# A change to a kernel

A Trainium2 kernel in Tile. Each change is traced through the code before it is run; then its result is given, and at the end why.

## The inputs

From the reference program:

~~~python
D_MODEL = 1024
BATCH = 1
SEQ = 128
DEPTH = 1
DEC_BATCH = 1
DEC_SEQ = 512
PAST_LEN = 128
GRID_W = 64
HEAD_DIM = 64
RW_HEADS = 8
RW_WIDTH = RW_HEADS * HEAD_DIM
NA_HEADS = 8
NA_WIDTH = NA_HEADS * HEAD_DIM
LORA_DECAY = 64
LORA_ICLR = 64
LORA_GATE = 128
NA_ROWS = 8
NA_COLS = 16
NA_QCOLS = 16
NA_KCOLS = 32
Q_BLOCK = 128
FF_HIDDEN = -(-8 * D_MODEL // (3 * 256)) * 256
RW_COLS = 3 * RW_WIDTH + 2 * LORA_DECAY + 2 * LORA_ICLR + LORA_GATE
NA_IN_COLS = 3 * NA_WIDTH
IN_COLS = RW_COLS + NA_IN_COLS + 2 * D_MODEL
RW_SPLITS = (RW_WIDTH, 2 * RW_WIDTH, 3 * RW_WIDTH,
             3 * RW_WIDTH + 2 * LORA_DECAY,
             3 * RW_WIDTH + 2 * LORA_DECAY + 2 * LORA_ICLR)
IN_SPLITS = (RW_COLS, RW_COLS + NA_IN_COLS, RW_COLS + NA_IN_COLS + D_MODEL)
RMS_EPS = 1e-6
GN_EPS = 64e-5
L2_EPS = 1e-12
NEG_INF = -1e30
kernel_name = "hybrid_rwkv7_natten_prefix_step"
~~~

The reference program's inputs, by name, type and shape:

~~~text
x_prompt: float32 [1, 128, 1024]
x_sample: float32 [1, 512, 1024]
state_rwkv: float32 [1, 1, 2, 8, 64, 64]
cache_na_k: float32 [1, 1, 128, 8, 64]
cache_na_v: float32 [1, 1, 128, 8, 64]
c: float32 [1, 1024]
c_ctx: float32 [1024]
norm1_g: float32 [1, 1024]
norm2_g: float32 [1, 1024]
w_ada: float32 [1, 1024, 6144]
b_ada: float32 [1, 6144]
w_in: float32 [1, 1024, 5504]
shift_mu: float32 [1, 2, 1920]
rw_w0: float32 [1, 2, 512]
rw_w_up: float32 [1, 2, 64, 512]
rw_a0: float32 [1, 2, 512]
rw_a_up: float32 [1, 2, 64, 512]
rw_g_up: float32 [1, 128, 512]
rw_k_k: float32 [1, 512]
rw_k_a: float32 [1, 512]
rw_r_k: float32 [1, 8, 64]
rw_ln_g: float32 [1, 512]
rw_ln_b: float32 [1, 512]
na_q_g: float32 [1, 64]
na_k_g: float32 [1, 64]
na_rpb: float32 [1, 8, 15, 31]
w_o_rwkv: float32 [1, 512, 1024]
w_o_na: float32 [1, 512, 1024]
w_out: float32 [1, 1024, 1024]
ffn_w1: float32 [1, 1024, 2816]
ffn_w3: float32 [1, 1024, 2816]
ffn_w2: float32 [1, 2816, 1024]
~~~

## The kernel

This version passes the check below. Parts that the changes do not touch are left out, as marked.

~~~python
from contextlib import ExitStack
import concourse.bass as bass
import concourse.tile as tile
from concourse import mybir
from concourse._compat import with_exitstack
F32 = mybir.dt.float32
F32R = mybir.dt.float32r
AF = mybir.ActivationFunctionType
ALU = mybir.AluOpType
PSUM = bass.MemoryType.PSUM
DRAM = bass.MemoryType.DRAM
P = 128
NT = 640
NS = 512
H2 = 320
DEC_C = 0.6065306597126334
NFT = 22
WST = 2
ADA = 6
XB, WAB, FA = 4, 8, 2
START = {mybir.EngineType.PE}
TCARGS = dict(schedule_with_timeline_sim=True)
PRM = dict(
    order=("l0 l1 k0 r0 v0 l2 g0 g1 g2 k1 g3 r1 g4 g5 v1 g6 g7 k2 r2 g8 g9 v2 g10 g11 k3 r3 g12 g13 v3 g15 g14 a0 a1 a2 "
     "a3 b0 b1 b2 b3"),
    plan=(
        "22.0 0.0 2.0 4.0",
        ("0.0.0 2.0.0 2.0.1 10.0.0 2.0.1 2.0.1 2.0.1 2.0.1 2.0.1 2.0.0 10.0.0 2.0.0 2.0.0 10.0.0 2.0.0 "
         "2.0.0 2.0.0 10.0.0 2.0.0 2.0.0 2.0.0 2.0.0 2.0.0 2.0.0 2.0.0 2.0.0 2.0.0 2.0.0 2.0.0 2.0.0 "
# ... lines 30 to 48 stand in the diff
        ("10.3 0.0 5.1 5.2 0.0 5.1 5.2 0.0 5.1 5.2 0.0 5.1 5.2 0.0 5.1 5.2 0.0 5.1 5.2 0.0 5.1 5.2 0.0 "
         "6.1 8.2 6.0"),
        "2 0 6 6 6 4 4 5 2 0 5 1 1 0 0"),
    qp=((0, 0, 7, 6, 7), (2, 5, 4, 4, 3, 2, 5, 3, 1)), ada=2, pa=1, pd=0,
    lw=(0, 0, 0, 0, 0, 2, 2, 2, 2, 2, 2, 2, 2, 2, 2, 2),
    n2=("48:A0S0 60:A1S1R0X0 72:A2S2R1X1 74:R2T0 76:U0X2H0J0 86:T1U1H1J1 89:W0 94:T2U2H2J2W1 104:F2G2 108:A3 "
     "120:W2S3A4R3W3S4X3R4X4 186:T3U3H3J3 198:T4U4H4J4 206:K0D1M0D3D2P2D4K1K2Q2V0K3N0 222:K5K7K6K8M2P3K4Q3V2N2"),
    te="dddddddd", pf=2, se="pddd", oe="d", w0="s3 s1 s2 s4 ha la hb lb",
    wf=(
        "P1 p Q1 -hc -hd -lc",
        "u -ld P4 Q4 M1",
        ">s3 V1 N1 g >s1",
        "z >s2 >ha M3",
        "v V3 N3 >s4 >la",
        "w >hb >lb",
        ""),
    wt=(
        "<x -hc <h p -hd -lc <m",
        "u -ld <i <o",
        ">s3 g >s1",
        "z >s2 >ha",
        "v >s4 >la",
        "w >hb >lb",
        ""),
    fp=(6, 12, 18), h2e="dpddddpddd", x0e="a", ze="aa", y2=1, y1=0, sc=3, sr=3, sp=1, mg=1.915, h1=0.952,
    h2=0.91, jobs=((2, 9, 28), (2, 9, 28), (2, 9, 28), (2, 8, 28)),
    mds=((4, 12), (4, 12), (4, 12), (4, 12)), bud=((1.8, 0.8), (1.3, 1.8)), off=6, tk=2, h3=1,
    h4=1.07, g1=2, km="dddddddd", kb="ddpd", ma="d", yo="pppd", r0="pd", rl=(0, 0, 0), lh=(0, 0, 1, 1),
    wl="dddddddddppppppppppppppppppppppdddpdddd", nu=9, lg=14, jo=(2, 0, 1), na=(
        "6.0.12.0.1 6.0.12.0.0 6.0.12.0.0 0.0.18.0.2 6.0.12.0.0 6.0.12.0.2 6.0.12.0.0 6.0.12.0.2 6.0.12.0.0 6.0.12.0.2 "
        "6.0.12.1.0 6.1.12.1.2 6.2.12.2.0 6.1.12.0.2 6.2.12.2.0 6.2.12.2.2 6.3.14.2.0 0.0.20.2.2.2 6.2.14.2.0 "
        "0.0.20.0.0 6.5.18.2.0 10.0.10.0.0"))
MANUAL = {mybir.EngineType.PE}
FIRST = {mybir.EngineType.PE, mybir.EngineType.Pool, mybir.EngineType.DVE, mybir.EngineType.Activation}
CO = {}
_o = 0
for _n, _w in (("mu0", 15), ("mu1", 15), ("w0", 8), ("a0", 8), ("kk", 4), ("ka", 4), ("rk", 4),
               ("lg", 4), ("lb", 4), ("qg", 1), ("kg", 1), ("n1", 8), ("n2", 8), ("bada", 48),
               ("c", 16)):
    CO[_n] = _o
    _o += _w
NCOL = _o
KO = {}
_o = 0
for _n, _w in (("ident", 128), ("blkj", 128), ("blk1", 128), ("strict", 64), ("incl", 64),
               ("blk2", 2), ("sel", 2), ("scan", 640), ("nam", 96)):
    KO[_n] = _o
    _o += _w
NCONST = _o
def V(ap, dims, off=0):
    return bass.AP(ap.tensor, ap.offset + off, [list(ap.ap[0])] + [list(d) for d in dims])
@with_exitstack
def body(ctx: ExitStack, tc: tile.TileContext, xs, xp, cols, consts, w_ada, b_row, w_rw, w_qkv,
         w_o, w_out, w13, w2, lup, stt, ck, cv, rpbp, kgrow,
         y_p, y_s, o_st, o_k, o_v):
    nc = tc.nc
    pe, act, dve, pool, sp = nc.tensor, nc.scalar, nc.vector, nc.gpsimd, nc.sync
    def open_pool(stack, name, bufs=1, space=None):
        if space is None:
            return stack.enter_context(tc.tile_pool(name=name, bufs=bufs, reuse_waits="tile"))
        return stack.enter_context(tc.tile_pool(name=name, bufs=bufs, reuse_waits="tile", space=space))
    def right_pool(stack, name):
        return stack.enter_context(tc.tile_pool(name=name, bufs=1, reuse_waits="tile", side="right"))
    cp = open_pool(ctx, "cp")
    hstack = ExitStack()
    right_pool(ctx, "edge").tile([P, 56], F32, name="edge")
    hp = right_pool(hstack, "hp")
    wpool, rot = [], []
    def weights(st, *bufs):
        wpool.append((open_pool(st, nm("wp")),) + bufs)
    dp = open_pool(ctx, "dp", space=DRAM)
    cn = [0]
    def nm(s):
        cn[0] += 1
        return f"{s}_{cn[0]}"
    K = cp.tile([P, KO["nam"]], F32, name="K")
    C = cp.tile([P, NCOL], F32, name="C")
    sp.dma_start(C, cols)
    def kc(n, w, rows=slice(0, P)):
        return K[rows, KO[n]:KO[n] + w]
# ... lines 129 to 134 left out
    def wdma(src, home=None):
        if len(rot) > 1 and home is None:
            rot.append(rot.pop(0))
        pl, nst, nhl = (rot if home is None else wpool)[-1 if home is None else home] if rot else wpool[-1]
        st = pl.tile([P, 1024], F32, tag="wst", bufs=nst, name=nm("wst"))
# ... lines 140 to 152 left out
    def wcast(w, eng=None):
# ... lines 154 to 156 left out
        if eng is pool:
            act.activation(lo[:, :n], st[:, :n], AF.Copy, scale=-1.0)
            pool.dma_start(lo[:, :n].bitcast(F32), st[:, :n], accum_op=ALU.add)
        act.copy(hi[:, :n], st[:, :n])
        if eng is not pool:
# ... lines 162 to 169 left out
    def wload(src, eng=None):
        return wcast(wdma(src), eng)
    def eng_of(c):
        return dve if c == "d" else pool
    def split(hi, lo, src, eng=dve):
        act.copy(hi, src)
        eng.tensor_tensor(out=lo, in0=src, in1=hi.bitcast(F32), op=ALU.subtract)
    def feat_gen(ps, chunk, act_hl, nk, t0, t1, width=128, wcol=0, k0=0):
# ... lines 178 to 211 left out
    def ada_mm(ps, w, kt, n=512, c0=0):
# ... lines 213 to 217 left out
    def rms_rstd(pl, ssq, n, scale, eps, bufs=2):
# ... lines 219 to 234 left out
    def tok_gen(pss, pp, lhs_hl, chunks, kts, toks, tag="acc", bufs=5, tail=1, keep=None, eng=None, late=()):
# ... lines 236 to 239 left out
        ws, n0 = [] if keep is None else keep, len(chunks) - tail
        for ci, src in enumerate(chunks):
            ws.append(src if isinstance(src, (tuple, list)) else wload(src, eng))
# ... lines 243 to 281 left out
        return hp.tile([P, 2, NT], F32R, tag=f"hp{i}{j}", bufs=1, name=f"{n}{i}{j}")
# ... lines 283 to 295 left out
    nf = open_pool(nstack, "nf")
    nk_t = lambda n, shape: nf.tile(shape, F32, tag="nk5", bufs=1, name=nm(n))
# ... lines 298 to 328 left out
    def norm_x(i):
        xn = tok_norm(sb, xt[i])
        for q in range(2):
# ... lines 332 to 334 left out
            (act.copy if q else dve.tensor_copy)(xT[:, 4 * q:4 * q + 4, i * 128:(i + 1) * 128],
                                                 V(ps[:, :], [[128, 4], [1, 128]]))
    def mod_part(k0, n, c0):
# ... lines 338 to 350 left out
        for g, (a, b) in enumerate(((0, 512), (512, NT))):
# ... lines 352 to 363 left out
    with s0:
        with tc.manual_schedule(engines=START):
# ... lines 366 to 386 left out
            for i, n in enumerate(PRM["qp"][0]):
# ... lines 388 to 394 left out
            for n in PRM["qp"][1]:
# ... lines 396 to 402 left out
    kp = right_pool(hs, "kp")
# ... lines 404 to 412 left out
        return kp.tile([P, 643], F32, tag="pre", bufs=4, name=nm("pre"))[:, :NT]
    def p65_t():
        return kp.tile([P, 10, 65], F32, tag="P65", bufs=2, name=nm("P65"))
    def kk_t():
        return kp.tile([P, NT], F32, tag="kk", bufs=1, name=nm("kk"))
    def bv_t():
        return kp.tile([P, NT], F32, tag="bv", bufs=2, name=nm("bv"))
# ... lines 420 to 427 left out
    def beside(gen, budget):
        a = d = 0
        while a < budget[0] and d < budget[1]:
# ... lines 431 to 433 left out
            else:
                c = next(gen, None)
                if c is None:
                    return
            a, d = a + c[0], d + c[1]
    def proj_gen(ci, out, ps_, usb, utag, ubufs, w):
# ... lines 440 to 444 left out
        later(lambda: act.copy(U[:, 1:321], ps0[:, :H2]))
        ps1 = ps_()
        yield from feat_gen(ps1, w, (hh, hl), 8, H2, NT)
        def u_out():
            act.copy(U[:, 321:513], ps1[:, 0:192])
            act.copy(U[:, 514:642], ps1[:, 192:320])
# ... lines 451 to 474 left out
    def gate2_gen(i, w, ps_, gsb, gtag):
        dst = trw_d[i] if i < 8 else tna_d[i - 8]
        ps = [ps_(), None]
        for kts in ((0, 1), (2, 3), (4, 5), (6, 7)):
            for hf, (a, b) in enumerate(halves):
                if ps[hf] is None:
                    ps[hf] = ps_()
                for kt in kts:
                    for n, (u, x) in enumerate(((w[0], hh), (w[0], hl), (w[1], hh))):
# ... lines 484 to 492 left out
        for hf, (a, b) in enumerate(halves):
# ... lines 494 to 501 left out
    def prep_dma(ct, S, upw, eng=sp):
        S.upw = upw
        eng.dma_start(upw[:, 0:512], lup[ct, :, 0:512])
        S.gup = kp.tile([P, 128], F32, tag="gup", bufs=2, name=nm("gup"))
        eng.dma_start(S.gup, lup[ct, :, 512:640])
    def prep_cast(S):
        upw = S.upw
        S.uh = kp.tile([P, 4, 128], F32R, tag="uh", bufs=1, name=nm("uh"))
        S.ul = UL
        act.copy(V(S.uh[:, 0, :], [[1, 512]]), upw[:, 0:512])
# ... lines 512 to 515 left out
    def parts(ct, k):
        return ((0, 320), (320, NT)) if ct and PRM[k] else ((0, NT),)
    def prep_a(ct, S, tpps, mid=None):
        S.Dt = kp.tile([P, 2, 10], F32, tag="Dt", bufs=2, name=nm("Dt"))
        S.P65 = [None, None]
        S.pre = []
        S.BK = []
# ... lines 523 to 540 left out
        for (a, b) in parts(ct, "pa"):
            act.activation(sqt[:, a:b], kt_[:, a:b], AF.Square, scale=col("kk", ct))
        yield 2, 0
        ps = tpps()
# ... lines 545 to 554 left out
        for (a, b) in parts(ct, "pa"):
            act.copy(V(sqt, [[64, (b - a) // 64], [1, 64]], a), V(rk[:, :], [[1, (b - a) // 64], [0, 64]], a // 64))
# ... lines 557 to 562 left out
        S.kk = kk = kk_t()
# ... lines 564 to 568 left out
        for d in range(2):
# ... lines 570 to 573 left out
            dve.tensor_scalar(out=tw, in0=tw, scalar1=0.5, scalar2=0.5, op0=ALU.mult, op1=ALU.add)
            yield 0, 0.5
            for (a, b) in parts(ct, "pd"):
                dve.tensor_tensor_scan(tw[:, a:b], K[:, KO["scan"] + a:KO["scan"] + b], tw[:, a:b], 0.0,
                                       op0=ALU.mult, op1=ALU.add)
                yield 0, 1.6 * (b - a) / 640
            S.P65[d] = P65 = p65_t()
            pool.memset(P65[:, :, 0:1], 1.0)
            for (a, b) in parts(ct, "pa"):
                act.activation(P65[:, a // 64:b // 64, 1:65], V(tw, [[64, (b - a) // 64], [1, 64]], a), AF.Exp,
                               scale=-DEC_C)
                yield 0.9 * (b - a) / 640, 0
            act.copy(S.Dt[:, d, :], P65[:, :, 64])
            for (a, b) in parts(ct, "pa"):
                act.activation(tw[:, a:b], tw[:, a:b], AF.Exp, scale=DEC_C)
                yield 0.9 * (b - a) / 640, 0
            if mid and not d:
                yield from mid()
    def prep_b(ct, S, d):
        S.NK = [nk_t("NK", [P, 2, NT])]
        yield from prep_nk(ct, S, d)
        yield from prep_bk(ct, S, d)
    def prep_nk(ct, S, d):
        ta, NK = S.pre[d][1], S.NK[-1]
        for (a, b) in parts(ct, "pa"):
            act.activation(NK[:, 1, a:b], ta[:, a:b], AF.Identity, scale=dcol(dhka, ct), bias=dcol(dka1, ct))
            yield 0.9 * (b - a) / 640, 0
        dve.scalar_tensor_tensor(out=c64(NK[:, 0, :]), in0=c64(ta), scalar=1.0,
                                 in1=c64(S.kk[:, :], d), op0=ALU.add, op1=ALU.mult)
        yield 0, 1.0
        for (a, b) in parts(ct, "pd"):
            n = (b - a) // 64
            dve.tensor_tensor(out=V(NK[:, 1, :], [[64, n], [1, 64]], a), in0=V(NK[:, 1, :], [[64, n], [1, 64]], a),
                              in1=V(kt_[:, :], [[-64, n], [-1, 64]], 639 - a) if d else
                              V(kt_[:, :], [[64, n], [1, 64]], a), op=ALU.mult)
            yield 0, 0.9 * (b - a) / 640
    def prep_bk(ct, S, d):
        Pin, NK = S.pre[d][0], S.NK.pop(0)
        BK = V(f5()[:, :], [[128, 10], [64, 2], [1, 64]])
        S.BK.append(BK)
        dve.scalar_tensor_tensor(out=BK[:, :, 0, :], in0=c64(NK[:, 0, :]), scalar=-0.5, in1=c64(Pin),
                                 op0=ALU.mult, op1=ALU.mult)
        yield 0, 1.3
        eng = eng_of(PRM["km"][2 * ct + d])
        eng.tensor_tensor(out=BK[:, :, 1, :], in0=c64(NK[:, 1, :]), in1=c64(Pin), op=ALU.mult)
        yield 0, 0.8 if eng is dve else 0
        if d == 0:
            S.bv = bv_t()
            for (a, b) in parts(ct, "pa"):
# ... lines 623 to 631 stand in the diff
            rr, ro = slice(64 * d, 64 * d + 64), slice(64 - 64 * d, 128 - 64 * d)
            act.copy(LX[i][d][rr, :], lg_[rr, :])
            dve.tensor_tensor(out=LX[i][d][ro, :], in0=lg_[rr, :], in1=LX[i][d][rr, :].bitcast(F32),
                              op=ALU.subtract)
        if i == 2:
            later(lambda: act.activation(lg_, lg_, AF.Tanh, scale=0.5), (0.8, 0), 15)
            later(lambda: dve.tensor_scalar(out=lg_, in0=lg_, scalar1=0.5, scalar2=0.5, op0=ALU.mult, op1=ALU.add),
                  (0, 0.5), 20)
            return
        if i == 0:
            later(lambda: act.activation(lg_, lg_, AF.Tanh), (0.8, 0), 15)
        for d in range(2):
            later(lambda d=d: two(d), (0.8, 0.8), 20 + 6 * d)
    def some(n):
        for _ in range(n):
            if not next(fill, False):
                break
    def unit(g, e):
        i, eng = int(g[1:]), eng_of(e)
        if g[0] in "ab":
            return 48 if g[0] == "a" else 36, lambda: merge_load(g[0], i), \
                lambda w: merge_cast(g[0], i, w, eng), lambda w: merge_gen(g[0], i, w)
        if g[0] == "g":
            return 48, lambda: wdma(w_rw[15 + i]), lambda w: wcast(w, eng), \
                lambda w: (gate2_gen if i == PRM["lg"] else gate_gen)(i, w, flps, sb, gtag[-1])
        ci, dst = {"k": (4 + i, kt_), "r": (i, rt_), "v": (8 + i, vp0), "l": (12 + i, lg_)}[g[0]]
        return 48, lambda: wdma(w_rw[ci]), lambda w: wcast(w, eng), \
            lambda w: proj_gen(ci, dst, flps, sb, "U", len(gtag), w) if g[0] != "l" else lora_gen(i, w)
    marks = {None, "M0"}
    wait = {f"k{c}": f"M{c - 1}" for c in range(1, 4)}
    wait.update({f"{x}{c}": f"{y}{c - 1}" for c in range(1, 4) for x, y in ("rR", "vI")})
    wait.update({f"a{i}": "A3" for i in range(2, 4)})
    wait.update({f"b{i}": "O2" for i in range(4)})
    done = set()
    def stream(order):
        us = [unit(*ge) for ge in zip(order, PRM["wl"])]
        ds, ws = [us[0][1]()], []
        def cast(i):
            if len(ws) == i < len(us):
                ws.append(us[i][2](ds[i]))
        cast(0)
        ds.append(us[1][1]())
        yield True
        for i, g in enumerate(order):
            while wait.get(g) not in marks:
                yield False
            n, f = us[i][0], us[i][3]
            cast(i)
            it = f(ws[i])
# ... lines 681 to 695 left out
    def need(*gs):
        while not done.issuperset(gs):
            assert next(fill), gs
        tick(99)
    with s1:
# ... lines 701 to 720 left out
        with s1a:
            for b, dst, gcol in ((0, qT, dcol(dqg)), (1, kT, col("kg"))):
                pss = tok_block(pp, (hh, hl), blkch(b), list(range(8)), range(5)) if b else psq
                if b == 0:
# ... lines 725 to 731 left out
                    act.copy(kcT, V(pst[:, :], [[128, 4], [1, 128]]))
                for i in range(5):
                    qr = tb.tile([P, 512], F32, tag="qr", bufs=5, name=nm("qr"))
                    act.copy(qr, pss[i])
                    sq = tb.tile([P, 512], F32, tag="sq", bufs=2, name=nm("sq"))
                    act.activation(sq, qr, AF.Square)
                    ssq = tb.tile([P, 8], F32, tag="ssq", bufs=2, name=nm("ssq"))
                    dve.tensor_reduce(out=ssq, in_=V(sq[:, :], [[64, 8], [1, 64]]),
# ... lines 740 to 768 left out
            fill = stream(PRM["order"].split())
# ... lines 770 to 772 left out
            for i in range(5):
                if i < 4:
                    vt = tb.tile([P, 512], F32, tag="vt", bufs=2, name=nm("vt"))
                    act.copy(vt, pss[i])
                    sp.dma_start(vn_d[i * 128:(i + 1) * 128, :], vt)
                else:
                    act.copy(vpr, pss[i])
# ... lines 780 to 787 left out
        with ExitStack() as s1b:
# ... lines 789 to 797 left out
            def na_l(k):
# ... lines 799 to 812 left out
                for hd, (L, m) in enumerate(ls):
# ... lines 814 to 832 left out
            def na_t(k):
                ps = [pt_() for _ in range(2)]
                for (L, m), pst in zip(blk[k], ps):
# ... lines 836 to 838 left out
                for (L, m), pst in zip(blk[k], ps):
                    w = L.shape[1]
                    pts.append(tb.tile([P, 384], F32, tag="PT", bufs=4, name=nm("PT"))[:, :w])
                    act.copy(pts[-1], pst[:, :w])
                blk[k] = pts
            def na_o(k):
                ft, j = divmod(k, 5)
                if j == 0:
                    on[ft] = [tb.tile([P, NT], F32R, tag=f"on{i}", bufs=1, name=nm("on")) for i in range(2)]
                pso = pp.tile([P, 512], F32, tag="po", bufs=1, name=nm("po"))
                vts = (*vch[j], cvt) if j < 4 else (vpr,)
                for c, vt in enumerate(vts):
# ... lines 851 to 856 left out
                else:
                    split(on[ft][0][:, 512:640], on[ft][1][:, 512:640], pso[:, :128])
                    for t, t_d in zip(on[ft], o_d):
# ... lines 860 to 864 left out
            def ada_w(g, kt):
                ws = [tb.tile([P, 1024], F32, tag="wa", bufs=2, name=nm("wa")), f5()[:, 0:1024]]
                for i, w in enumerate(ws):
# ... lines 868 to 894 left out
            def prep_0():
                need("l0", "l1", "k0")
                S.NK = [nk_t("NK", [P, 2, NT])]
# ... lines 898 to 902 left out
            off[0] = PRM["off"]
            with tc.manual_schedule(engines=FIRST):
                for k, step in enumerate(PRM["na"].split()):
# ... lines 906 to 933 left out
                need(*PRM["order"].split()[:PRM["nu"]])
            gtag.pop()
    with ExitStack() as s3:
# ... lines 937 to 939 left out
        Nt = sb.tile([P, 64, 20], F32, name="Nt")
# ... lines 941 to 953 left out
        def inv_sqrt_bcast(sqt, scale, eps, ps_):
# ... lines 955 to 959 left out
            r = kp.tile([P, 10], F32, tag="r10", bufs=2, name=nm("r10"))
            dve.tensor_scalar(out=r, in0=ps[:, :10], scalar1=scale, scalar2=eps, op0=ALU.mult,
                              op1=ALU.add)
            pool.tensor_tensor(out=r, in0=r, in1=mhalf[:, :10], op=ALU.pow)
            yield
            yield
            act.copy(c64(sqt), V(r[:, :], [[1, 10], [0, 64]]))
            yield
            pa, pb = ps_(), ps_()
            for i in range(5):
                o = pa[:, i * 128:(i + 1) * 128] if i < 4 else pb[:, :128]
                pe.transpose(o, sqt[:, i * 128:(i + 1) * 128], ident)
            yield
            return pa, pb
        def line(sl, d):
            return sl + (0 if d == 0 else 12 if sl < 8 else 2)
        def bonus(ct, S):
            dve.scalar_tensor_tensor(out=S.bv, in0=S.bv, scalar=dcol(dhrk, ct), in1=rt_,
                                     op0=ALU.mult, op1=ALU.mult)
            yield
            for hf in range(2):
                hs_ = slice(hf * H2, (hf + 1) * H2)
                ps = wps()
                pe.matmul(ps[:, :H2], kc("blk1", 128), S.bv[:, hs_], start=True, stop=True)
                yield
                dve.tensor_tensor(out=S.bv[:, hs_], in0=ps[:, :H2], in1=v[:, hs_], op=ALU.mult)
                yield
            marks.add(f"R{ct}")
        def akr(S, d):
            c = slice(10 * d, 10 * d + 10)
            for h in range(2):
                rr = hrows[h]
                dve.tensor_tensor(out=AG[rr, c, h, :], in0=c64(S.kk[rr, :], d), in1=S.P65[d][rr, :, 0:64], op=ALU.mult)
        def r_(S, d, eng):
            eng.tensor_tensor(out=R_[:, 10 * d:10 * d + 10, :], in0=c64(rt_[:, :], d), in1=S.P65[d][:, :, 1:65],
                              op=ALU.mult)
        parts8 = ((0, 8), (12, 20), (8, 12))
        def sq(t, n):
            return V(t[:, :], [[64, n], [1, 64]])
        def n_job(S, *parts):
            ps = [wps() for _ in parts]
            for i in range(parts[0][1] - parts[0][0]):
                for bk in range(2):
                    for (l0, _), t in zip(parts, ps):
                        l = l0 + i
                        for h in range(2):
                            own, r0 = hrows[h], 64 * (h ^ l // 10) + 32 * bk
                            pe.matmul(t[r0:r0 + 32, 64 * i:64 * i + 64],
# ... lines 1008 to 1015 stand in the diff
            pv = wps()
            pg, pr = wps(), (wps(), wps())
            for l in range(l0, l1):
                if l0 == 0:
                    turn(pv, l, 0)
                if l0 > 8:
                    flip(pv, l, f0)
                o_ = slice(64 * (l - l0), 64 * (l - l0) + 64)
                b, k = (S.BK[l // 10][:, l % 10, i, :] for i in range(2))
                for h in range(2):
                    pe.matmul(pg[hrows[1 - h], o_], k[hrows[h], :], AG[hrows[h], l, h, :], start=True, stop=True)
                for x, i in ((b, 0), (k, 1)):
                    for h in range(2):
                        pe.matmul(pr[h][hrows[h ^ i], o_], x[hrows[h], :], R_[hrows[h], l, :],
                                  start=True, stop=True)
            if l0 == 8:
                for l in range(f0, l1):
                    flip(pv, l, f0)
            ls = slice(l0, l1)
            if l0 == 0:
                v_out(pv, 0, 8, 0)
            else:
                v_out(pv, f0, l1 - f0)
            def masks():
                for h in range(2):
                    oth = hrows[1 - h]
                    dve.tensor_tensor(out=AG[oth, ls, h, :], in0=sq(pg, n)[oth],
                                      in1=V(K[oth, :], [[0, n], [1, 64]], KO["strict"]), op=ALU.mult)
                for h in range(2):
                    dve.tensor_tensor(out=TG[:, ls, h, 1, :], in0=sq(pr[h], n),
                                      in1=V(K[:, :], [[0, n], [1, 64]], KO["incl"]), op=ALU.mult)
            return masks
        def v_job(S, l0, l1):
            if l0 != 8:
                return
            pv = wps()
            for l in range(8, 10):
                turn(pv, l, 8)
            v_out(pv, 8, 2, 0)
        def turn(pv, l, l0):
            for h in range(2):
                pe.matmul(pv[hrows[h], 64 * (l - l0):64 * (l - l0) + 64], v[hrows[h], 64 * l:64 * l + 64],
                          idh(h), start=True, stop=True)
        def v_out(pv, l0, n, x=1):
            for h in range(2):
                act.copy(ZV[hrows[1 - h], l0:l0 + n, h, :], sq(pv, n)[hrows[h ^ x]])
        def flip(pv, l, l0):
            for h in range(2):
                oth = hrows[1 - h]
                pe.matmul(pv[oth, 64 * (l - l0):64 * (l - l0) + 64], J2[oth, :], ZV[oth, 19 - l, h, :],
                          start=True, stop=True)
        def t_job(S, l0, l1):
            n = l1 - l0
            pt = wps(), wps()
            for l in range(l0, l1):
                o_ = slice(64 * (l - l0), 64 * (l - l0) + 64)
                for i in range(2):
                    for h in range(2):
                        pe.matmul(pt[h][hrows[h ^ i], o_], S.BK[l // 10][hrows[h], l % 10, i, :], idh(h),
                                  start=True, stop=True)
            for h in range(2):
                act.copy(TG[:, l0:l1, h, 0, :], sq(pt[h], n))
        def st_load(ct, h, eng):
            eng.dma_start(V(ZV[hrows[h], 0, h, :], [[12 * 128, 2], [1, 64]]), stt[hrows[h], ct, :, :])
        def main(ct, S):
            for h in range(2):
                if ct:
                    st_load(ct, h, sp)
                pool.memset(ZV[hrows[h], 8:11:2, h, :], 0.0)
# ... lines 1085 to 1095 stand in the diff
            dve.transpose(RL, V(Nt[:, 0, :], [[20, 32], [1, 32]]))
            for b in (16, 8, 4, 2, 1):
                pool.memset(V(RL[:, 0, :], [[66 * b, 16 // b], [32, b], [1, b]], b), 0.0)
            pool.memset(V(RL[:, 0, :], [[33, 32]]), 1.0)
            yield 2.5
# ... lines 1101 to 1109 stand in the diff
                        dst = V(RL[:, s + 1, :], [[32, n]], j)
                        dve.scalar_tensor_tensor(out=dst, in0=x, scalar=RL[:, s, j:j + 1], in1=dst,
                                                 op0=ALU.mult, op1=ALU.add)
                elif n <= PRM["sr"]:
                    x = RL[:, s, 0:s]
                    for i in range(s + 1, 32):
                        dst = RL[:, i, 0:s]
                        dve.scalar_tensor_tensor(out=dst, in0=x, scalar=RL[:, i, s:s + 1], in1=dst,
                                                 op0=ALU.mult, op1=ALU.add)
                else:
                    cuts = (0, n // 2, n) if PRM["sp"] else (0, n)
                    todo = []
                    for (a, b) in zip(cuts, cuts[1:]):
                        prv = V(pr[:, :], [[s, b - a], [1, s]], 128 if a else 0)
                        dve.tensor_tensor(out=prv, in0=V(RL[:, s + 1 + a, :], [[32, b - a], [0, s]], s),
                                          in1=V(RL[:, s, :], [[0, b - a], [1, s]]), op=ALU.mult)
# ... lines 1126 to 1131 stand in the diff
                    masks.pop(0)()
                if s in (29, 30) and stores:
                    act.dma_start(*stores.pop(0))
                if s in jobs:
                    for f in (v_job, t_job):
                        f(S, *jobs[s])
                    masks.append(g_job(S, *jobs[s]))
                yield
            RT = V(f5()[:, :], [[32, 32], [1, 32]])
            dve.transpose(RT, V(RL[:, 0, :], [[1, 32], [32, 32]]))
            T = V(f5()[:, :], [[32, 32], [1, 32]])
            dve.transpose(T, RL)
            for f in masks:
                f()
            Hs = nk_t("Hs", [P, 40, 32])
            lohi = [(slice(64 * h, 64 * h + 32), slice(64 * h + 32, 64 * h + 64)) for h in range(2)]
            yield 2
            phs = [wps(), wps()]
            for p in range(10):
                for g in range(2):
                    for x, (lo_, _) in enumerate(lohi):
                        pe.matmul(phs[g][lohi[x ^ g][1], p * 32:(p + 1) * 32], V(Nt[lo_, 32, :], [[20, 32]], 10 * g + p),
                                  V(RT[lo_, 0, :], [[32, 32]], 10 * g + p), start=True, stop=True)
            for g in range(2):
                gs = slice(10 * g, 10 * g + 10)
                for x in range(2):
                    act.copy(Hs[lohi[x][1], gs, :], V(phs[g][lohi[x ^ g][1], :], [[32, 10], [1, 32]]))
                for x in range(2):
                    for (src, dst, c_) in zip(lohi[x], lohi[x ^ g], (0, 32)):
                        dve.tensor_copy(Rt[dst, gs, c_:c_ + 32], V(T[src, 0, :], [[1, 10], [32, 32]], 10 * g))
                yield 1.5 * PRM["mg"]
            prs = [wps(), wps()]
            for p in range(10):
                for g in range(2):
                    for x, (_, hi_) in enumerate(lohi):
                        pe.matmul(prs[g][lohi[x ^ g][0], p * 32:(p + 1) * 32], Hs[hi_, 10 * g + p, :],
                                  V(T[hi_, 0, :], [[32, 32]], 10 * g + p), start=True, stop=True)
            for g in range(2):
                gs = slice(10 * g, 10 * g + 10)
                for x in range(2):
                    (dve.tensor_copy if x else act.copy)(Rt[lohi[x][0], gs, 32:64],
                                                         V(prs[g][lohi[x][0], :], [[32, 10], [1, 32]]))
            yield 0.5 * PRM["mg"]
        def carry(ct, S, last):
            Dt = S.Dt
            S.y = y = out_t()
            zf = sb.tile([P, 2, 64], F32, tag="zf", bufs=1, name=nm("zf"))
            Y = [wps(), wps()]
            begun, back = [], []
            def y_out(i):
                a, n = ((0, 512), (512, 128))[i]
                for h in range(2):
                    act.copy(y[hrows[h], a:a + n], Y[i][hrows[1 - h], 0:n])
# ... lines 1185 to 1189 left out
            def once(t, h):
                first = not any(b is t and i == h for b, i in begun)
# ... lines 1192 to 1196 left out
            for s in range(8):
# ... lines 1198 to 1200 left out
                for g, (sl, d, l) in enumerate(items):
# ... lines 1202 to 1205 left out
                act.copy(x0[:, :ng, :], V(px[:, :], [[64, ng], [1, 64]]))
# ... lines 1207 to 1209 left out
                todo = [(g, i) for g, i in enumerate(items) if i[0] != 7]
                if todo:
                    pn = wps()
                for g, (sl, d, l) in enumerate(items):
# ... lines 1214 to 1224 left out
                if s == 7 and not PRM["lh"][ct]:
# ... lines 1226 to 1228 left out
                for g, (sl, d, l) in enumerate(items):
# ... lines 1230 to 1232 left out
                for h in range(2):
                    own = hrows[h]
                    for g, (sl, d, l) in enumerate(items):
                        if g % 2 == 0:
                            dl = items[g + 1][2] - l
                            act.copy(V(ZV[own, l, h, :], [[128 * dl, 2], [1, 64]]),
                                     V(px[own, :], [[64, 2], [1, 64]], 64 * g))
                if s == 7 and PRM["lh"][ct]:
# ... lines 1241 to 1265 left out
        def out(ct, S):
# ... lines 1267 to 1269 left out
            for hf in range(2):
# ... lines 1271 to 1273 left out
                act.copy(yc[:, hs_], ps[:, :H2])
# ... lines 1275 to 1281 left out
            dve.tensor_tensor(out=yc, in0=yc, in1=S.bv, op=ALU.add)
            yield
            for hf in range(2):
# ... lines 1285 to 1289 left out
                if not hf:
                    if ct < 3:
                        yo = kp.tile([P, 643], F32R, tag="pre", bufs=4, name=nm("yo"))[:, :NT], yc
                    else:
                        o3.extend(kp.tile([P, NT], F32R, tag=t, bufs=1, name=nm("o3")) for t in ("kt", "rt"))
                        yo = o3
                split(yo[0][:, hs_], yo[1][:, hs_], yc[:, hs_], eng_of(PRM["yo"][ct]))
                yield
            if ct < 3:
                stores.extend((o_d[i][4 + ct], t) for i, t in enumerate((yo[0].bitcast(F32), yc)))
# ... lines 1300 to 1307 left out
        def o_load(a, b):
            if not o:
                o.extend(Two([]) for _ in range(2))
            for q in sorted(set(range(a, b)) - got):
                got.add(q)
                for i, (t, t_d) in enumerate(zip(o, o_d)):
# ... lines 1314 to 1323 left out
        def merge_cast(g, i, w, eng):
            if g == "b" and not i:
                gate_load()
            return wcast(w, eng)
# ... lines 1328 to 1330 left out
                gates.append(sb.tile([P, NT], F32, tag="mx", bufs=2, name=nm("mx")))
                sp.dma_start(gates[-1], trw_d[len(gates) - 1])
        def merge_gen(g, i, w):
            k0, nk = (0, 4) if g == "a" else (4, 3)
            for j in range(2):
# ... lines 1336 to 1338 left out
                for (a, b) in halves:
# ... lines 1340 to 1343 left out
                    def rest(a=a, b=b, ps=ps, c8=c8):
                        if g == "a":
                            act.copy(mt[c8][:, a:b], ps[:, :b - a])
# ... lines 1347 to 1350 left out
                                                 op0=ALU.add, op1=ALU.mult)
                        eng_of(PRM["ma"]).tensor_tensor(out=mt[c8][:, a:b], in0=mt[c8][:, a:b], in1=t[:, a:b], op=ALU.add)
                    later(rest, (0.45, 0) if g == "a" else (0, 1.0))
        copied = set()
        def gate_a():
            ts = []
            def load():
                if len(ts) < 8:
                    ts.append(pre_t())
                    sp.dma_start(ts[-1], tna_d[len(ts) - 1])
            for _ in range(3):
                load()
            yield 0, 0
            for c8 in range(8):
                load()
                for (a, b) in halves:
                    while (c8, a) not in copied:
                        yield 9, 9
                    dve.scalar_tensor_tensor(out=mt[c8][:, a:b], in0=ts[c8][:, a:b], scalar=1.0, in1=mt[c8][:, a:b],
                                             op0=ALU.add, op1=ALU.mult)
                    yield 0, 0.45
        wo = []
        plan = iter([[int(x) for x in p.split(".")] for stage in PRM["plan"] for p in stage.split()])
        def weave(gen, others=(), bud=None):
            for _ in (_ for g in ((0,), gen, (0,)) for _ in g):
                p = next(plan)
                for _ in range(p[0]):
                    if not next(fill, False):
                        break
                for o_, n in zip(others, p[1:]):
                    if bud:
                        if n == 3 and pend and pend[0][0] <= 0:
                            pend.pop(0)[2]()
                        if 0 < n < 3:
                            beside(o_, bud[n - 1])
                        continue
                    for _ in range(n):
                        next(o_, None)
                tick(PRM["tk"])
        def prep(ct, S):
            yield from prep_a(ct, S, wps)
            for d in range(2):
                yield from prep_b(ct, S, d)
        with tc.manual_schedule(engines=FIRST):
            for d in range(2):
                akr(S, d)
            pool.memset(Nt, 0.0)
            og = iter(())
            for ct in range(4):
# ... lines 1400 to 1407 stand in the diff
                late = [lambda: st_load(0, 0, act), lambda: st_load(0, 1, act)] if ct == 0 else []
                if ct < 3:
                    upw = sb.tile([P, NT], F32, tag="mx", bufs=2, name=nm("upw"))
                    if ct:
                        prep_dma(ct + 1, S2, upw)
                    else:
                        late.append(lambda: prep_dma(1, S2, upw, act))
                weave(inv(ct, S, late), (og, bg))
                drain(og)
                marks.add(f"I{ct}")
                if ct < 3:
                    need(f"k{ct + 1}")
                    prep_cast(S2)
                    pg = prep(ct + 1, S2)
                else:
                    pg = gate_a()
                    wos = nk_t("wos", [P, 1280])
                    sp.dma_start(V(wos[:, :], [[128, 8], [1, 128]]), w_o[:, :, 896:1024].rearrange("c p n -> p c n"))
                    def wo_cast():
                        wo.extend(f5()[:, 0:1024].bitcast(F32R) for _ in range(2))
                        split(wo[0], wo[1], wos[:, 0:1024])
                    later(wo_cast, (0.95, 1.1), 18)
                def last():
                    if ct == 3:
                        need("a3")
# ... lines 1433 to 1445 stand in the diff
                og = out(ct, S)
                S = S2
            weave(og)
            c0 = wload(w_out[0], pool)
            need(*(f"b{i}" for i in range(4)))
    pp = open_pool(ctx, "pp4", bufs=3, space=PSUM)
    mh, ml = hilo("m")
    def last_gen():
        ts_ = []
        for c8 in range(8):
            t = pre_t() if c8 < 4 else trp.tile([P, NT], F32, tag="tr", bufs=4, name=nm("tr"))
            sp.dma_start(t, trw_d[c8])
            ts_.append(t)
        for c8, t in enumerate(ts_):
            for (a, b) in halves:
                ps = pp.tile([P, 512], F32, tag="tp", name=nm("fl"))
                for n, (w, x) in enumerate(((wo[0], o3[0]), (wo[0], o3[1]), (wo[1], o3[0]))):
                    pe.matmul(ps[:, :H2], w[:, c8 * 128:c8 * 128 + 128], x[:, a:b], start=n == 0, stop=n == 2)
                dve.scalar_tensor_tensor(out=t[:, a:b], in0=t[:, a:b], scalar=1.0, in1=ps[:, :H2],
                                         op0=ALU.add, op1=ALU.mult)
                dve.tensor_tensor(out=t[:, a:b], in0=mt[c8][:, a:b], in1=t[:, a:b], op=ALU.add)
                act.copy(mh[:, c8, a:b], t[:, a:b])
                pool.tensor_tensor(out=ml[:, c8, a:b], in0=t[:, a:b], in1=mh[:, c8, a:b].bitcast(F32),
                                   op=ALU.subtract)
                yield
    def w_out_gen(pss, ws, toks, **kw):
        return tok_gen(pss, pp, (mh, ml), ws, list(range(8)), toks, **kw)
    pss = {}
    trp = open_pool(hs, "trp")
    weights(hs, 2, 2)
    w0 = w_out_gen(pss, [c0] + [w_out[q] for q in range(1, 4)], range(5), eng=pool, late=(0, 1, 2))
    with tc.manual_schedule(engines=MANUAL | {mybir.EngineType.DVE}):
        for h, _ in enumerate(last_gen()):
            for _ in range(PRM["lw"][h]):
                next(w0)
        drain(w0)
    hs.close()
    nstack.close()
    xpool = open_pool(ctx, "xpool")
    x2 = [xpool.tile([P, 1024], F32, name=f"x2_{i}") for i in range(5)]
    G = xpool.tile([P, 2, 1024], F32, name="G")
    m2 = xpool.tile([P, 24, 2], F32, name="m2")[:, 0:8, :]
    s2 = xpool.tile([P, 8, 2], F32, name="s2")
    for i in range(5):
        sp.dma_start(x2[i], xs[i * 128:(i + 1) * 128, :] if i < 4 else xp)
    def load_gate(b):
        ad = adr[:, :]
        for g in range(2):
            sp.dma_start(G[:, g, :], bass.AP(ad.tensor, ad.offset + g * 6144 + b * 512, [[0, P], [1, 1024]]))
    def add_gated(ps, i, n, c, a=0, b=512):
# ... lines 1496 to 1534 left out
        ps = nr[i][q] = pp.tile([P, 512], F32, tag="tp", name=nm("xt"))
# ... lines 1536 to 1540 left out
        g, ps = 0 if i < 4 else 1, nr[i][q]
# ... lines 1542 to 1554 left out
    def n_split(i, q, second=False):
        if second:
            n_mod(i, q, cuts(i)[1:])
        for n, p0, p1, a in cuts(i)[1:] if second else cuts(i)[:1]:
            sl = slice(a, a + p1 - p0)
            split(*[B2[q, n][p_][:, :, sl] for p_ in range(2)], hq[q, n][:, :, sl],
                  pool if PRM["h2e"][2 * i + q] == "p" else dve)
    TQ = {1: (0, 0), 3: (0, 1), 2: (1, 1), 4: (1, 0)}
    BT = {}
    def t_sum(i):
        a, b = {1: ((0, 1), (0, 0)), 3: ((1, 1), (0, 1)), 2: ((1, 1), (0, 0)), 4: ((1, 0), (1, 1))}[i]
        eng_x(PRM["te"][i - 1]).tensor_tensor(out=hq[TQ[i]], in0=hq[a], in1=hq[b], op=ALU.subtract)
    def t_hi(i):
        act.copy(BT[i][0], hq[TQ[i]])
    def t_lo(i):
        eng_x(PRM["te"][3 + i]).tensor_tensor(out=BT[i][1], in0=hq[TQ[i]], in1=BT[i][0].bitcast(F32), op=ALU.subtract)
# ... lines 1571 to 1576 left out
    at, cnt = [(int(n), e) for n, e in (x.split(":") for x in PRM["n2"].split())], [0]
    def beside(gen):
        for _ in gen:
            cnt[0] += 1
            while at and at[0][0] <= cnt[0]:
                for e, i in zip(*[iter(at.pop(0)[1])] * 2):
# ... lines 1583 to 1594 left out
    def mm4(ps, w, o_, x, first=True, last=True, more=False):
        for kt in range(4):
            c_ = slice(o_ + kt * 128, o_ + kt * 128 + 128)
            for n, (w_, x_) in enumerate(((w[0], x[0]), (w[0], x[1]), (w[1], x[0]))):
# ... lines 1599 to 1603 left out
        ps = cps[2 * ft + n] = []
# ... lines 1605 to 1620 left out
        p1, p3 = cps.pop(i)
        act.activation(ca[i], p1[:, :H2], AF.Silu)
        dve.tensor_tensor(out=ca[i], in0=ca[i], in1=p3[:, :H2], op=ALU.mult)
    def conv_hi(i):
        act.copy(conv_u(i)[0], ca[i])
# ... lines 1626 to 1631 left out
    def w_hl(w, src, width=1024):
        _, _, pl, nhl = w
        r = []
        def hi():
            r.extend(pl.tile([P, 1024], F32R, tag=t, bufs=nhl, name=nm(t)) for t in ("whi", "wlo"))
            act.copy(r[0][:, :width], src())
# ... lines 1638 to 1640 left out
    def w_sum(ft, i):
# ... lines 1642 to 1648 left out
        eng_x(PRM["se"][i - 1]).tensor_tensor(out=o_, in0=x, in1=y, op=op)
# ... lines 1650 to 1656 left out
    def pair(ft, tag, old, now, nxt):
# ... lines 1658 to 1668 left out
        out = dict(p=lambda: act.copy(p1, A_), u=lambda: add(u2, B_, p1),
                   g=lambda: act.activation(a[:, :H2], A_, AF.Silu),
                   z=lambda: add(u3, B_, p1), v=lambda: add(c2[:, H2:], C_, u3), w=lambda: add(c2[:, :H2], B_, p1),
                   x=lambda: add(u2, C_, u2), h=lambda: act.activation(a[:, H2:], u2, AF.Silu), m=mul, i=lambda: act.copy(u[ft][:, 0, :], a),
                   o=lambda: eng_x(PRM["oe"]).tensor_tensor(out=u[ft][:, 1, :], in0=a, in1=u[ft][:, 0, :].bitcast(F32),
# ... lines 1674 to 1678 left out
        for j, (ps, k, o_, x_, st) in enumerate(prods):
            for _ in mm4(ps, w[k], o_, x_, first=st, more=not st):
                pass
            for e in PRM["wf" if ft == FA else "wt"][j].split():
# ... lines 1683 to 1711 left out
    def first_prep(i):
# ... lines 1713 to 1715 left out
        else:
            run(now, PRM["w0"].split()[i - 1])
    fts = [list(range(a, b)) for a, b in zip((0,) + PRM["fp"], PRM["fp"] + (NFT,))]
    with tc.manual_schedule(engines=FIRST):
# ... lines 1720 to 1724 left out
        for part, fs in enumerate(fts):
            old, first, todo = {}, [], [f for f in fs if f >= FA]
            for j, ft in enumerate(todo):
# ... lines 1728 to 1730 left out
                else:
                    nxt = {}
                    for k, f in zip("ab", fs[0:4:2]):
# ... lines 1734 to 1738 left out
            for n in range(2):
# ... lines 1740 to 1742 left out
                if n == 0:
                    first = [wload(w2c(1, f)) for f in fs[0:2 * PRM["pf"]:2]]
                elif not fin:
                    w_stage(fs[-1] + 1)
                    now = preps(fs[-1] + 1)
                    run(now, PRM["w0"])
                for i, t in pss.items():
                    down_out(i, t, n, fin, part)
def _consts():
# ... lines 1752 to 1772 left out
    for ty, (j, band) in enumerate(((0, 0), (1, 8), (3, 32))):
# ... lines 1774 to 1779 left out
def _layout(x):
# ... lines 1781 to 1789 left out
    parts = dict(mu0=cols(mu[0]), mu1=cols(mu[1]), w0=cols(x["rw_w0"][0]), a0=cols(x["rw_a0"][0]),
# ... lines 1791 to 1795 left out
    a["cols"] = hd([parts[n] for n in CO], 1)
# ... lines 1797 to 1823 left out
def _build(arrays):
# ... lines 1825 to 1828 left out
    args += [nc.dram_tensor(f"out_{i}_dram", s, F32, kind="ExternalOutput").ap()
             for i, s in enumerate(_OUTS)]
# ... lines 1831 to 1842 left out
~~~

## The check

Each version is built for the chip and then run in the instruction-level simulator with its race detector on. The run must end, and the outputs must be finite and agree with the reference within bounds. A version can fail by a data race, a semaphore race, a deadlock, NaN or inf, wrong values, a read of memory that it has not written, or a refusal by the build. The simulator fills memory that was never written with NaN and refuses most reads of bytes that still belong to an earlier tile. Tile gives a tile its slot at its first write; tiles of one tag take their slots in the order in which the code first writes them, while other ready work may be reordered; a deadlock over slots is found when the kernel is built. The race detector takes semaphore waits and drains, with what follows from them, as order. Queue order serves between TensorE's matmuls and transposes, except in the row-tile case below; on another engine it does not order a compute instruction's write after an earlier compute instruction's read, whatever the distance. It also counts as data races, when nothing orders them, two engines on one PSUM bank and 32-partition quadrant, reads included; two matmuls from different row tiles of one tiling mode into one bank and quadrant; and two Pool instructions in which different Q7 cores both read or both write the same 16 partitions, the cores being counted from each operand's start partition. A wait on an engine's compute instruction covers its earlier compute instructions. Most reads of SBUF or PSUM bytes last written under another tensor's name are refused, padding included.

## Change 1, to the kernel above

~~~diff
--- before.py
+++ after.py
@@ -30,19 +30,19 @@
          "5.0.0 24.0.0 20.0.0 10.0.0 8.0.0 8.0.0 0.0.0"),
         ("10.0 1.0 7.1 5.2 0.0 7.1 7.2 0.0 7.1 7.2 0.0 8.1 12.2 0.0 7.1 7.2 0.0 7.1 7.2 0.0 6.1 6.2 "
          "0.0 8.1 7.2 6.0"),
-        "22.0 2.0 2.0 2.0",
+        "8.0 2.0 9.0 9.0",
         ("0.0.0 0.0.0 2.0.1 10.0.0 1.0.0 2.1.1 2.1.1 2.1.1 2.1.1 1.1.1 10.0.0 3.1.0 2.0.0 2.0.0 2.0.0 "
          "2.1.0 2.1.0 10.0.0 2.1.0 2.1.0 2.1.0 2.1.0 2.1.0 2.1.0 12.0.0 2.0.0 2.0.0 2.0.0 2.0.0 2.0.0 "
          "5.0.0 24.0.0 20.0.0 10.0.0 8.0.0 8.0.0 0.0.0"),
         ("10.0 0.0 7.1 7.2 0.0 7.1 7.2 0.0 7.1 7.2 0.0 7.1 7.2 0.0 7.1 7.2 0.0 6.1 7.2 0.0 7.1 7.2 0.0 "
          "7.1 7.2 6.0"),
-        "22.0 2.0 0.0 5.0",
+        "8.0 2.0 9.0 10.0",
         ("0.0.0 10.0.0 2.0.1 10.0.0 2.0.0 2.1.1 2.1.1 2.1.2 2.1.1 2.1.0 10.0.0 2.0.0 2.0.0 2.0.0 2.1.0 "
          "2.1.0 2.1.0 10.0.0 2.1.0 2.1.0 2.1.0 3.1.0 4.1.0 2.1.0 2.0.0 2.0.0 2.0.0 4.0.0 2.0.0 2.0.0 "
          "5.0.0 24.0.0 18.0.0 8.0.0 9.0.0 8.0.0 0.0.0"),
         ("10.0 0.0 8.1 14.2 0.0 7.1 7.2 0.0 7.1 7.2 0.0 0.1 6.2 0.0 7.1 7.2 0.0 7.1 7.2 0.0 7.1 7.2 "
          "0.0 7.1 7.2 6.0"),
-        "32.2 0.0 0.0 0.0",
+        "16.2 0.0 8.0 8.0",
         ("0.0.0 16.1.0 8.1.1 9.0.0 2.1.0 8.1.1 1.1.1 0.1.1 0.1.1 0.1.1 4.1.0 14.1.0 6.1.0 6.1.0 6.1.0 "
          "6.1.0 6.1.0 7.1.0 6.0.0 6.0.0 6.0.0 6.0.0 6.0.0 6.0.0 7.0.0 6.0.0 6.0.0 6.0.0 6.0.0 6.0.0 "
          "6.0.0 6.0.0 11.0.0 8.0.0 8.0.0 2.0.0 0.0.0"),
@@ -623,9 +623,13 @@
                 act.copy(S.bv[:, a:b], NK[:, 1, a:b])
                 yield 0.9 * (b - a) / 640, 0
         else:
-            eng = eng_of(PRM["kb"][ct])
-            eng.tensor_tensor(out=S.bv, in0=S.bv, in1=V(NK[:, 1, :], [[-1, 640]], 639), op=ALU.add)
-            yield 0, 0.8 if eng is dve else 0
+            def both():
+                dve.tensor_tensor(out=S.bv, in0=S.bv, in1=V(NK[:, 1, :], [[-1, 640]], 639), op=ALU.add)
+            if ct:
+                S.both = both
+            else:
+                both()
+                yield 0, 0.8
     def lora_gen(i, w):
         yield from proj_gen(12 + i, lg_, flps, sb, "U", len(gtag), w)
         def two(d):
@@ -1008,8 +1012,9 @@
                                       S.BK[l // 10][own, l % 10, 0, 32 * bk:32 * bk + 32],
                                       V(AG[own, l, h, :], [[0, 2], [1, 32]], 32) if bk else AG[own, l, h, :],
                                       start=True, stop=True)
-            for (l0, l1), t in zip(parts, ps):
-                act.copy(V(Nt[:, 0, :], [[1, l1 - l0], [20, 64]], l0), sq(t, l1 - l0))
+            for i, ((l0, l1), t) in enumerate(zip(parts, ps)):
+                cp_ = dve.tensor_copy if i and l1 - l0 == 8 else act.copy
+                cp_(V(Nt[:, 0, :], [[1, l1 - l0], [20, 64]], l0), sq(t, l1 - l0))
         def g_job(S, l0, l1):
             n = l1 - l0
             f0 = max(l0, 10)
@@ -1085,11 +1090,8 @@
             n_job(S, *parts8[:2])
             yield
             n_job(S, (8, 10), (10, 12))
+            r_(S, 0, dve)
             yield
-        def r_late(ct, S):
-            need(f"r{ct}", f"v{ct}")
-            for d in range(2):
-                r_(S, d, dve)
         def inv(ct, S, late):
             jobs, mds = dict(zip(PRM["jobs"][ct], (parts8[i] for i in PRM["jo"]))), PRM["mds"][ct]
             RL = nk_t("RL", [P, 40, 32])[:, :32, :]
@@ -1101,9 +1103,9 @@
             pr = sb.tile([P, 256], F32, tag="pr", bufs=1, name=nm("pr"))
             masks = []
             for s in range(1, 31):
-                if ct and PRM["rl"][ct - 1] == s:
-                    r_late(ct, S)
                 n = 31 - s
+                if s == 2:
+                    r_(S, 1, dve)
                 if s <= PRM["sc"]:
                     x = V(RL[:, s + 1, :], [[32, n]], s)
                     for j in range(s):
@@ -1126,6 +1128,8 @@
                         todo.append((V(RL[:, s + 1 + a, :], [[32, b - a], [1, s]]), prv))
                     for dst, prv in todo:
                         dve.tensor_tensor(out=dst, in0=dst, in1=prv, op=ALU.add)
+                if s == 3 and ct:
+                    S.both()
                 if s in (14, 17, 20) and late:
                     late.pop(0)()
                 if s in mds:
@@ -1400,8 +1404,6 @@
                 bg = bonus(ct, S)
                 weave(main(ct, S), (og,))
                 if ct == 0:
-                    for d in range(2):
-                        r_(S, d, dve)
                     pool.memset(Rt, 0.0)
                 marks.add(f"A{ct}")
                 S2 = Ct()
@@ -1433,13 +1435,9 @@
                     drain(pg)
                     marks.add(f"M{ct + 1}")
                     if ct < 3:
-                        if PRM["rl"][ct] == 0:
-                            need(f"r{ct + 1}", f"v{ct + 1}")
                         for d in range(2):
                             akr(S2, d)
-                        if PRM["rl"][ct] == 0:
-                            for d in range(2):
-                                r_(S2, d, dve)
+                        need(f"r{ct + 1}", f"v{ct + 1}")
                 hold[0] = True
                 weave(carry(ct, S, last), (pg,), PRM["bud"])
                 hold[0] = False
~~~

### Trace

1. Hunks in order.
 - Plan strings: the `main` stages of ct 1, 2 and 3 get new pull counts; the `inv` and `carry` strings stay.
 - `prep_bk`, d = 1: the add of reversed `NK[:, 1, :]` into `S.bv` becomes a closure `both` on DVE. It runs at once for ct 0 and is stored as `S.both` for ct 1 to 3.
 - `n_job`: the second part's PSUM copy into `Nt` goes to DVE when the part has 8 lines.
 - `main`: `r_(S, 0, dve)` is added after the second `n_job`; `r_late` is deleted.
 - `inv`: `r_late` is replaced by `r_(S, 1, dve)` at s == 2, and `S.both()` is added at s == 3 for ct > 0.
 - Outer loop: `r_` at ct 0 is removed; after `akr` the `r_` calls go, and `need(r, v)` stands unconditionally.

2. Plan lengths. `main` shows two yields in its printed tail, and `weave` adds one entry before and one after, so 4 entries; "8.0 2.0 9.0 9.0" has 4. The `inv` walk is 1 + 1 (`yield 2.5`) + 30 (s = 1..30) + 1 (`yield 2`) + 2 + 1 + 1 = 37. The ct 1 string has 15 + 15 + 7 = 37. The iterator stays aligned.

3. `n_job` on DVE. `parts8[:2]` is ((0, 8), (12, 20)). Part i = 1 has 8 lines, so DVE reads `ps[1]`, while ScalarE reads `ps[0]`. The call `n_job(S, (8, 10), (10, 12))` has length 2, so both copies stay on ScalarE. Could the two engines meet in one PSUM bank? `ps = [wps() for _ in parts]` takes two tiles, and two live PSUM tiles have separate banks. DVE takes one PSUM input and writes fp32 SBUF, which is legal. The `Nt` columns are disjoint, 0..7 against 12..19 in steps of 20. The loop variable `i` is reused only after the matmul loop. This closes on the two separate tiles.

4. `R_`. The d = 0 half covers lines 0..9 and is written in `main`. The d = 1 half, lines 10..19, is written at s == 2. Jobs are `(2, 9, 28)`, for ct 3 `(2, 8, 28)`, with `jo=(2, 0, 1)`, so s = 2 runs `parts8[2]` = (8, 12), which reads `R_` lines 8 to 11. In the loop body `r_(S, 1, dve)` precedes `g_job`, so the write is traced first and Tile supplies the wait. `S.P65` and `rt_` are ready: `need(f"r{ct + 1}", ...)` stands before `carry`, and for `rt_` the next projection waits on mark `R{ct}`, added at the end of `bonus`. Does bonus complete only after s = 2? It yields five times from the third entry on, one pull per entry at most in the early part, so `R{ct}` comes well after. The `R_` side holds.

5. `S.both`: which tile does it read? In `prep_b`, `S.NK = [nk_t("NK", [P, 2, NT])]`, and `nk_t` is `nf.tile(shape, F32, tag="nk5", bufs=1, ...)`. In `prep_bk`, `NK = S.NK.pop(0)`, and the closure keeps that tile for d = 1. It is 2 × 640 = 1280 fp32 per partition, in the only slot of tag "nk5".

6. Question: who asks for that slot before `S.both()` runs? `inv` opens with `RL = nk_t("RL", [P, 40, 32])[:, :32, :]`: same tag, one slot. Its first write is `dve.transpose(RL, V(Nt[:, 0, :], ...))`.
 - ct = 0: `both()` runs inside `prep_bk`, so the NK of d = 1 has its last reader before `RL` is written. `inv(0)` can get the slot.
 - Prep for ct = 1 runs as `pg` during `carry(0)`, and `drain(pg)` finishes it. The NK of d = 0 ends with the `act.copy` into `S.bv` and the `eng.tensor_tensor` into `BK`. The NK of d = 1 then takes the slot, and its remaining reader is the stored closure.
 - ct = 1: `main` runs and reads no NK in its printed lines. `inv(1)` then issues `dve.transpose(RL, ...)`, which needs the slot, so it must wait for every accessor of the NK of d = 1. One of those accessors is the `dve.tensor_tensor` of `both`, issued at s == 3.

7. Question: can the scheduler move `both` ahead of the transpose? The block is under `tc.manual_schedule(engines=FIRST)`, and `FIRST` contains `mybir.EngineType.DVE`. So DVE keeps the code's order: transpose into `RL`, then the s = 1 and s = 2 work, then `both`. The transpose waits for the NK release, the release waits for `both`, and `both` stands behind the transpose on the same engine. No other slot exists, since `bufs=1`. This is a closed cycle on every schedule, found during slot allocation at build. ct 2 and 3 would repeat it.

8. Order of `both` against `bonus`. In `inv` for ct = 1 the plan entries fall as follows: entry 0 before the generator starts, entry 1 after `yield 2.5`, entry 2 after s = 1. Entry 2 is "2.0.1", whose last field advances `bg` once. That step does `S.bv = (S.bv * dhrk) * rt_` in place. `both` at s = 3 would then add unscaled reversed NK to the already scaled `S.bv`. Further `bg` pulls come at entry 5, after s = 4, so the matmuls would take a wrong sum. This would be finite wrong values in the bonus term, but it needs a version that runs.

9. Remaining places. Operands of `both` are fp32 SBUF on all 128 partitions and legal on DVE, with the reversed step the old line already had. `need(r, v)` at `last` pulls `fill` after `akr`; its `wait` entries R{ct} and I{ct} are marked during or after `inv(ct)`, which precedes `carry`, so no stall appears in the printed lines.

10. Weighing. The PSUM copies, the `R_` moves and the plan lengths close. Two faults stand: the single "nk5" slot held by a read placed behind the next tile's first write on the same in-order engine, and the add that falls after the bonus scaling. The first is certain and is met while the kernel is built, before any values exist. The forecast is a deadlock at the `RL` transpose of ct = 1.

Verdict before the run: it deadlocks (chance of passing: 3 in 100).

### Result

The version deadlocked.

~~~text
DeadlockException: Deadlock detected!
Tile o00_7589 (needed by I-7590, InstDMACopy from kernel.py::1320) is waiting for a slot of tag 'hp00' of pool 'hp' (bufs=1); all of that tag's slots are held by h00_89.
Tile o10_7591 (needed by I-7592, InstDMACopy from kernel.py::1320) is waiting for a slot of tag 'hp10' of pool 'hp' (bufs=1); all of that tag's slots are held by h10_93.
Tile o01_7617 (needed by I-7618, InstDMACopy from kernel.py::1320) is waiting for a slot of tag 'hp01' of pool 'hp' (bufs=1); all of that tag's slots are held by h01_90.
Tile o11_7619 (needed by I-7620, InstDMACopy from kernel.py::1320) is waiting for a slot of tag 'hp11' of pool 'hp' (bufs=1); all of that tag's slots are held by h11_94.
Tile gup_705_4517 (needed by I-4518, InstDMACopy from kernel.py::506) is waiting for a slot of tag 'gup' of pool 'kp' (bufs=2); all of that tag's slots are held by gup_206_1219, gup_589_3413.
Tile mx_1083_8299 (needed by I-8300, InstDMACopy from kernel.py::1336) is waiting for a slot of tag 'mx' of pool 'p3' (bufs=2); all of that tag's slots are held by upw_704_4515, upw_857_6023.
Tile RL_706_4519 (needed by I-4520, InstStreamTranspose from kernel.py::1098) is waiting for a slot of tag 'nk5' of pool 'nf' (bufs=1); all of that tag's slots are held by NK_690_4333.
Tile wst_753_5111 (needed by I-5112, InstDMACopy from kernel.py::145) is waiting for a slot of tag 'wst' of pool 'wp_1' (bufs=2); all of that tag's slots are held by wst_715_4601, wst_738_4876.
If the tiles on a line above must be live at the same time, raise bufs= for their tag or give some of them another tag.
  line 1835, in kernel: nc = _build(arrays)
  line 1829, in _build: with tile.TileContext(nc, **TCARGS) as tc:
~~~

## Trying a fix

Steps 6 and 7 found it: RL_706 waits for the only nk5 slot, held by NK_690, whose reader both comes later on DVE. While NK and RL share the one nk5 slot, the repair must supply that read before the RL transpose and, by step 8, before the bonus scaling; the top of inv gives both orders.

~~~diff
--- before.py
+++ after.py
@@ -1096,4 +1096,6 @@
             jobs, mds = dict(zip(PRM["jobs"][ct], (parts8[i] for i in PRM["jo"]))), PRM["mds"][ct]
             RL = nk_t("RL", [P, 40, 32])[:, :32, :]
+            if ct:
+                S.both()
             dve.transpose(RL, V(Nt[:, 0, :], [[20, 32], [1, 32]]))
             for b in (16, 8, 4, 2, 1):
@@ -1129,6 +1131,4 @@
                     for dst, prv in todo:
                         dve.tensor_tensor(out=dst, in0=dst, in1=prv, op=ALU.add)
-                if s == 3 and ct:
-                    S.both()
                 if s in (14, 17, 20) and late:
                     late.pop(0)()
~~~

NK then has its last reader ahead of RL's first write on DVE, so the nk5 slot comes free for ct 1 to 3. The first bonus pull is at entry 2 of each inv plan, after the add, so S.bv is still unscaled. No yield or tile is added. The remaining risk is a fault that the deadlock hid, in the moved R_ writes or in the DVE copy of n_job; the printed lines show none. Chance of passing: 88 in 100.

The patched version passed the check.

The run bears out the cause and the forecast: the build ends, and the check finds no fault in the patched version. The deadlock did hide one fault of order by the code, the add after the bonus scaling of step 8, and the same move removes it. No run tested the moved `R_` writes, the DVE copy or the new pull counts alone, and the patched version was not run on a chip. The patch cures the fault for the check. It gives up only the add's place among the `inv` steps. By the printed lines the end of `main` would serve too.

## Why change 1 failed

The deciding rule comes from the code: with `bufs=1`, a tile's last reader must come before the next tile's first write when one engine, kept in code order by `manual_schedule(engines=FIRST)`, does both. Before the change the add ran inside `prep_bk`, so prep had finished with the tile before `inv` asked for its slot. The hp, gup, mx and wst lines are likely knock-on waits.

The add must also precede the first step of `bonus`, which scales `S.bv` in place.

On a chip. The build stops while the instructions are being ordered, so no program exists and nothing reaches a chip.

The trace in hindsight. Steps 5 to 7 decided it, and the message confirms the tag and both tiles. Step 4 is loose: `need(f"r{ct + 1}", f"v{ct + 1}")` is inside `last()`, which is passed to `carry`, and its call is not printed. The counts of 4 and 37 plan entries recount correctly. Step 8's second fault, the add after the bonus scaling, was not run; the patched version lacks it, since `both` runs before the first `bg` pull at entry 2. Steps 4 and 9 leaned partly on left-out lines. The patched version keeps the DVE copy in `n_job` and both moved `r_` calls, so the check accepts them together.

To carry over. When a read is deferred into a stored closure, list the tiles it captures, and check that on a manually ordered engine it still comes before the first write of the tile that needs its slot (with `bufs=1`, the next tile of the tag), and before any in-place update that has to see its result.
